# A change to a kernel

A Trainium2 kernel in Tile. Each change is traced through the code before it is run; then its result is given, and at the end why.

## The inputs

From the reference program:

~~~python
D_MODEL = 1024
BATCH = 1
SEQ = 512
DEPTH = 2
HALF = D_MODEL // 2
HGRN_HEADS = 4
HGRN_DIM = HALF // HGRN_HEADS
HGRN_CHUNK = 64
FOX_HEADS = 8
FOX_DIM = HALF // FOX_HEADS
LRU_WIDTH = HALF
LRU_BLOCKS = 8
LRU_BLOCK_DIM = LRU_WIDTH // LRU_BLOCKS
LRU_C = 8.0
CONV_WIDTH = 4
SB_HEADS = 8
SB_DIM = HALF // SB_HEADS
Q_BLOCK = 128
D_FF = -(-8 * D_MODEL // (3 * 256)) * 256
N_EVEN = (DEPTH + 1) // 2
N_ODD = DEPTH // 2
ALPHA = (2 * DEPTH) ** 0.25
BETA = (8 * DEPTH) ** -0.25
EVEN_IN = 7 * HALF + FOX_HEADS
ODD_IN = 2 * LRU_WIDTH + 3 * HALF
EPS = 1e-5
MLA_HEADS = 4
MLA_Q_LORA = 384
MLA_KV_LORA = 256
MLA_NOPE_DIM = 128
MLA_ROPE_DIM = 64
MLA_V_DIM = 128
MLA_WIDTH = MLA_HEADS * MLA_V_DIM
ROPE_THETA = 10000.0
MLSTM_HEADS = 4
MLSTM_HEAD_DIM = 64
MLSTM_WIDTH = MLSTM_HEADS * MLSTM_HEAD_DIM
MLSTM_CONV = 5
MLSTM_CHUNK = 64
FNET_GROUPS = 4
FNET_GROUP_DIM = 64
FNET_WIDTH = FNET_GROUPS * FNET_GROUP_DIM
MIX_WIDTH = MLA_WIDTH + MLSTM_WIDTH + FNET_WIDTH
def setup_inputs(seed=0):
    out = dict(first_inputs(seed))
    for name, value in second_inputs(seed + 1).items():
        if name != "x":
            out[name + "_2"] = value
    return out
def setup_inputs(seed=0):
    import zlib
    import numpy as np
    out = dict(_drawn_inputs(seed))
    spreads = {}
    factors = {'ev_fox_bf': 200.0,
     'hgrn_lb': 5.236,
     'ev_hgrn_norm_g': 8.0,
     'od_conv_b': 2.778,
     'od_gate_a_b': 8.0,
     'od_gate_x_b': 8.0,
     'ffn1_norm_2': 4.626,
     'mix_norm_2': 2.941,
     'mla_q_norm_2': 8.0,
     'mla_kv_norm_2': 8.0,
     'mlstm_conv_b_2': 3.094,
     'mlstm_i_bias_2': 8.0,
     'mlstm_head_norm_2': 22.623,
     'mlstm_skip_2': 8.0,
     'fnet_b_2': 14.085,
     'ffn2_norm_2': 6.132,
     'ple_gate_norm_2': 27.598,
     'ple_post_norm_2': 19.202,
     'final_norm_2': 21.867}
    for name, (base, spread) in spreads.items():
        noise = np.random.default_rng([zlib.crc32(name.encode()), seed]).standard_normal(out[name].shape)
        drawn = base * np.exp(spread * noise) if base else spread * noise
        out[name] = __import__('jax').numpy.asarray(drawn.astype(out[name].dtype))
    for name, factor in factors.items():
        out[name] = (out[name] * factor).astype(out[name].dtype)
    return out
~~~

## The kernel

This version passes the check below. Parts that the changes do not touch are left out, as marked.

~~~python
from contextlib import ExitStack
from itertools import chain, repeat
import numpy as np
import concourse.bass as bass
import concourse.tile as tile
from concourse import mybir
from concourse._compat import with_exitstack
F32 = mybir.dt.float32
F32R = mybir.dt.float32r
BF16 = mybir.dt.bfloat16
U8 = mybir.dt.uint8
I32 = mybir.dt.int32
# ... lines 13 to 15 left out
S = 512
D = 1024
# ... lines 18 to 22 left out
EPS2 = 1e-6
MAGIC = 12582912.0
LEVELS = (64, 32, 16, 8, 4, 2, 1)
HALF = (slice(0, 256), slice(256, 512))
# ... lines 27 to 127 left out
def pack_smalls(x):
    parts = {}
# ... lines 130 to 141 left out
        parts[n] = _cols(x[n + "_2"])
# ... lines 143 to 150 left out
    return where, np.ascontiguousarray(np.concatenate(list(parts.values()), axis=1))
def pack_blocks(x):
    parts = {"ga": _pair_blocks(x["od_gate_a_w"][0]), "gx": _pair_blocks(x["od_gate_x_w"][0])}
# ... lines 154 to 161 left out
    return where, np.ascontiguousarray(np.concatenate(list(parts.values()), axis=1))
def make_consts():
# ... lines 164 to 199 left out
    sc = 1.0 / np.sqrt(512.0 * 64.0)
# ... lines 201 to 205 left out
class K:
    def __init__(self, ctx, tc, aps, wwhere, swhere, bwhere, cwhere, debug=None):
        self.ctx, self.tc, self.nc = ctx, tc, tc.nc
        self.aps, self.ww, self.sw, self.bw, self.cw = aps, wwhere, swhere, bwhere, cwhere
# ... lines 210 to 214 left out
        self.wraw = P("wraw", 4)
        self.whl = P("whl", 3)
        self.tmp = P("tmp", 1)
        self.small = P("small", 1)
        self.mm = E(tc.tile_pool(name="mm", bufs=3, space=bass.MemoryType.PSUM))
        self.pss = E(tc.tile_pool(name="ps", bufs=2, space=bass.MemoryType.PSUM))
        self.pa = E(tc.tile_pool(name="pa", bufs=2, space=bass.MemoryType.PSUM))
        self.pc = E(tc.tile_pool(name="pc", bufs=1, space=bass.MemoryType.PSUM))
    def sc(self, name, i=0, n=1):
        o, _ = self.sw[name]
        return self.smalls[:, o + i:o + i + n]
    def cn(self, name):
        return self.cts[name]
    def load_consts(self, pool, names):
        o = self.cw[names[0]][0]
        n = sum(self.cw[k][1] for k in names)
        t = self.t("rsrow")[:, :n] if pool is None else pool.tile([128, n], F32, name="c_" + names[0])
        self.nc.gpsimd.dma_start(t, self.aps["consts"][:, o:o + n])
# ... lines 233 to 236 left out
    def as_bf16(self, pool, name):
        src = self.cn(name)
        t = pool.tile([128, src.shape[-1]], BF16, name="b_" + name)
        self.nc.vector.tensor_copy(t, src)
        return t
    def acc(self):
        return self.mm.tile([128, S], F32, tag="mm", name="mm")
    def ps(self, which):
        if which == "m":
            return self.acc()
        pool = {"s": self.pss, "a": self.pa, "c": self.pc}[which]
        return pool.tile([128, S], F32, tag="p" + which, name="p" + which)
    def t(self, tag):
        return self.tmp.tile([128, S], F32, tag=tag, name=tag, bufs=TMP[tag])
    def tap(self, name, ap):
        if self.debug is not None and name in self.debug:
            self.nc.sync.dma_start(self.debug[name], ap)
    def setup(self):
        nc, tc = self.nc, self.tc
        xT = self.aps["x"]
# ... lines 257 to 259 left out
        for cs in HALF:
            for i in range(8):
                nc.scalar.dma_start(self.h[i][:, cs], xT[i * 128:(i + 1) * 128, cs])
        n = self.aps["smalls"].shape[1]
        self.smalls = self.const.tile([128, n], F32, name="smalls")
        nc.scalar.dma_start(self.smalls, self.aps["smalls"])
        self.cts = {}
        self.load_consts(self.const, ["ident", "ca", "cb", "sel2", "selneg", "inv", "sgn"])
        for cs in HALF:
            for i in range(8):
                self.split(self.h[i][:, cs], self.xh[i][:, cs], self.xl[i][:, cs])
        self.ident = self.cn("ident")
        self.ones = self.const.tile([128, 128], F32, name="ones")
        nc.vector.memset(self.ones, 1.0)
        self.onesD = self.const.tile([128, 128], F32, name="onesD")
        nc.vector.memset(self.onesD, 1.0 / D)
# ... lines 276 to 279 left out
    def split(self, src, hi, lo, scale=None):
        nc = self.nc
        if scale is None:
            nc.scalar.copy(hi, src)
            nc.vector.tensor_tensor(lo, src, hi.bitcast(F32), op=ALU.subtract)
        else:
            nc.scalar.activation(hi, src, AF.Copy, scale=scale)
            nc.vector.scalar_tensor_tensor(lo, src, scale, hi.bitcast(F32), op0=ALU.mult, op1=ALU.subtract)
    def stack(self, st, lo, src, dup, scale=None):
        nc = self.nc
        lo = self.t("fh").bitcast(F32R) if lo is None else lo
        for e in range(2):
            r = slice(64 * e, 64 * e + 64)
            if scale is None:
                nc.scalar.copy(st[e][r], src[r])
            else:
                nc.scalar.activation(st[e][r], src[r], AF.Copy, scale=scale)
        for e in range(2):
            r = slice(64 * e, 64 * e + 64)
            if scale is None:
# ... lines 300 to 306 left out
    def wraw_load(self, name, i):
        off, n = self.ww[(name, i)]
        raw = self.wraw.tile([128, 1024], F32, tag="raw", name="raw")
        self.nc.sync.dma_start(raw[:, :n], self.aps["w"][off:off + 128 * n].rearrange("(p n) -> p n", p=128))
        return raw[:, :n]
    def wunit(self, name, i, tiles=None):
        raw = self.wraw_load(name, i)
        return self.wsplit(raw, tiles)
    def wsplit(self, raw, tiles=None):
        n = raw.shape[-1]
        if tiles is None:
            tiles = [self.whl.tile([128, 1024], F32R, tag=t, name=t) for t in ("whi", "wlo")]
        hi, lo = tiles[0][:, :n], tiles[1][:, :n]
        self.nc.scalar.copy(hi, raw)
        self.nc.vector.tensor_tensor(lo, raw, hi.bitcast(F32), op=ALU.subtract)
        return hi, lo
    def products(self, ps, w, xs):
        nc = self.nc
        n = len(xs)
        m = w[0].shape[-1] // n
        for k, (xh, xl) in enumerate(xs):
            wh, wl = (a[:, k * m:(k + 1) * m] for a in w)
            for i, (a, b) in enumerate(((wh, xh), (wh, xl), (wl, xh))):
                nc.tensor.matmul(ps[:m], a, b, start=(k == 0 and i == 0), stop=(k == n - 1 and i == 2))
    def gemm_halves(self, names):
        w = [self.wunit(*n) for n in names]
        ps = [self.acc() for _ in names]
        for cs in HALF:
            xs = [(a[:, cs], b[:, cs]) for a, b in self.xs]
            for a, o in zip(w, ps):
                self.products(o[:, cs], a, xs)
        return ps
    def gemm_steps(self, name, units, rhs, m=128, ps=None):
        nc = self.nc
        ps = self.acc() if ps is None else ps
        n = 3 * len(rhs)
        i = k = 0
        for idx, nk in units:
            hi, lo = self.wunit(name, idx)
# ... lines 346 to 354 left out
    def gemm_v_steps(self, name, nunits, per, width, lhs, first=0):
        nc = self.nc
        share = 512 // width
        banks = [self.acc() if i < 3 else self.ps("c") for i in range(4 // share)]
        ps = [banks[tb // share][:, tb % share * width:(tb % share + 1) * width] for tb in range(4)]
        nk = len(lhs)
        for u in range(nunits):
            hi, lo = self.wunit(name, first + u)
# ... lines 363 to 375 left out
    def finish(steps):
        while True:
            try:
                next(steps)
            except StopIteration as e:
                return e.value
    def gemm(self, *a, **k):
        return self.finish(self.gemm_steps(*a, **k))
    def gemm_v(self, *a, **k):
        return self.finish(self.gemm_v_steps(*a, **k))
    def stack_steps(self, w, name, i, tag, dup, scale=None):
        ps = yield from self.gemm_steps(name, ((i, 8),), self.xs)
# ... lines 388 to 392 left out
        nc.vector.scalar_tensor_tensor(v, v, -0.5, dst, op0=ALU.mult, op1=ALU.mult)
        nc.vector.tensor_tensor(v, v, dst, op=ALU.mult)
        nc.vector.scalar_tensor_tensor(dst, v, 1.5, dst, op0=ALU.add, op1=ALU.mult)
    def rows_from_sq(self, parts, denom, eps, out=None):
        nc = self.nc
        n = parts[0].shape[-1]
# ... lines 399 to 405 stand in the diff
        self.rsqrt(r, v)
        return r
    def sumsq(self, tiles):
        nc = self.nc
        acc = self.t("sqa")
        for i, x in enumerate(tiles):
            if i == 0:
                nc.scalar.activation(acc, x, AF.Square)
                continue
            sq = self.t("sq")
            nc.scalar.activation(sq, x, AF.Square)
            if i < len(tiles) - 1:
                nc.gpsimd.tensor_tensor(acc, acc, sq, op=ALU.add)
        return [acc, sq]
    def bound(self, ln=None, norm=None, kind="plain", defer=False):
        self.b_ln, self.b_norm, self.b_kind = ln, norm, kind
# ... lines 422 to 427 stand in the diff
        if m == 1:
            self.b_t = self.t("ft")
        if 1 <= m <= 5:
            nc.gpsimd.tensor_tensor(self.b_t, h[0] if m == 1 else self.b_t, h[m], op=ALU.add)
        if m == 5:
# ... lines 433 to 437 left out
    def take(self, m, half, src, scale=1.0):
        cs = HALF[half]
        x = self.h[m][:, cs]
        self.nc.vector.scalar_tensor_tensor(x, src, scale, x, op0=ALU.mult, op1=ALU.add)
        if self.b_ln is not None:
            if 1 <= m < 7:
                s = self.b_s[:, cs]
                (self.nc.vector if half else self.nc.gpsimd).tensor_tensor(s, self.h[0][:, cs] if m == 1 else s, x, op=ALU.add)
            self.square(m, half)
        else:
            self.square(m, half)
            if not self.b_defer:
                self.operand(m, half)
        if m == 7:
            if self.b_ln is None and self.b_defer:
                for k in (0, 4, 1, 5, 2, 6, 3, 7):
                    self.operand(k, half)
            self.done(half)
    def square(self, m, half):
        nc = self.nc
        cs = HALF[half]
        if m == 0:
            if half == 0:
                self.b_q = self.t("sqa")
            nc.scalar.activation(self.b_q[:, cs], self.h[m][:, cs], AF.Square)
# ... lines 463 to 469 stand in the diff
            return
        cs = HALF[half]
        g = None if self.b_norm is None else self.sc(self.b_norm[0], self.b_norm[1] * 8 + m)
        self.split(self.h[m][:, cs], self.xh[m][:, cs], self.xl[m][:, cs], scale=g)
    def done(self, half):
        nc = self.nc
        cs = HALF[half]
        h = self.h
        if self.b_ln is not None:
            mu, sq = self.ps("c")[:, :256], self.ps("s")[:, :256]
            nc.tensor.matmul(mu, self.onesD, self.b_s[:, cs], start=True, stop=False)
            nc.tensor.matmul(sq, self.onesD, self.b_q[:, cs], start=True, stop=False)
            nc.tensor.matmul(mu, self.onesD, h[7][:, cs], start=False, stop=True)
            nc.tensor.matmul(sq, self.onesD, self.b_last, start=False, stop=True)
            mus = self.t("ft")[:, cs]
            nc.scalar.copy(mus, mu)
# ... lines 486 to 489 left out
            r = self.t("fh")[:, cs]
            self.rsqrt(r, v)
            for m in range(8):
# ... lines 493 to 496 left out
                g, b = self.sc("lng", self.b_ln * 8 + m), self.sc("lnb", self.b_ln * 8 + m)
                if self.b_norm is None and not (self.b_kind == "seven" and half == 1 and m < 4):
# ... lines 499 to 502 left out
                else:
                    nc.scalar.activation(x, y, AF.Identity, scale=g, bias=b)
                if self.b_norm is not None:
                    self.operand(m, half)
                    self.square(m, half)
# ... lines 508 to 517 stand in the diff
    def xs(self):
        return list(zip(self.xh, self.xl))
    def out_halves(self, name, xs, nm, tiles, take):
        w = []
        for u in range(8 // nm):
            hi, lo = self.wunit(name, u, tiles(u))
            n = hi.shape[-1] // nm
            w += [(hi[:, k * n:(k + 1) * n], lo[:, k * n:(k + 1) * n]) for k in range(nm)]
        for half in range(2):
            for m in range(8):
                ps = self.acc()[:, :256]
                self.products(ps, w[m], [(a[:, HALF[half]], b[:, HALF[half]]) for a, b in xs])
                take(m, half, ps)
    def seven_operands(self, fp, rest):
        nc = self.nc
        L, R = HALF
        th, tl = [], []
        for j in range(4):
            if self.b_norm is None:
                xa, xb = self.h[j], self.h[j + 4]
            else:
                xa, xb = self.t("fa"), self.t("fa")
                for x, m in ((xa, j), (xb, j + 4)):
                    nc.vector.tensor_scalar(x, self.h[m], self.sc(self.b_norm[0], self.b_norm[1] * 8 + m), None, op0=ALU.mult)
            t1 = self.t("fh")[:, :256]
            tt = fp.tile([128, 3, 256], F32, name="tt", bufs=2)
            nc.vector.tensor_tensor(t1, xa[:, R], xa[:, L], op=ALU.subtract)
            nc.vector.tensor_tensor(tt[:, 0, :], xb[:, R], t1, op=ALU.subtract)
            nc.gpsimd.tensor_tensor(tt[:, 1, :], xb[:, R], xa[:, R], op=ALU.subtract)
            nc.gpsimd.tensor_tensor(tt[:, 2, :], xb[:, L], tt[:, 0, :], op=ALU.subtract)
            self.split(t1, self.xh[j][:, R], self.xl[j][:, R])
            a, b = (rest.tile([128, 3, 256], F32R, name=f"t{n}{j}") for n in "hl")
            self.split(tt, a, b)
            th.append(a)
            tl.append(b)
        part = lambda k0, cs: [(self.xh[k][:, cs], self.xl[k][:, cs]) for k in range(k0, k0 + 4)]
        late = lambda n: [(th[k][:, n, :], tl[k][:, n, :]) for k in range(4)]
        return {1: part(0, L), 2: part(4, L), 3: part(4, R), 5: part(0, R), 6: late(0), 7: late(1), 4: late(2)}
    def pair_steps(self, fp, name, q, x, tag):
# ... lines 557 to 560 left out
        s12, s34 = (fp.tile([128, 1024], F32, tag="sums", name="sums", bufs=2) for _ in range(2))
# ... lines 562 to 568 left out
        w4 = self.wsplit(a22, [fp.tile([128, 512], F32R, name=f"a22{n}", bufs=2) for n in "hl"])
        lo, hi = (lambda w: [a[:, :512] for a in w]), (lambda w: [a[:, 512:] for a in w])
        w = {1: lo(w1), 2: hi(w1), 5: lo(w2), 6: hi(w2), 7: lo(w3), 3: hi(w3), 4: w4}
        L, R = HALF
        o = fp.tile([128, 4, 256], F32, tag=tag, name=tag, bufs=2)
        a, b = self.ps("s"), self.ps("a")
        self.products(a[:, L], w[1], x[1])
        self.products(b[:, L], w[2], x[2])
        yield
        self.products(a[:, R], w[5], x[5])
        cc = self.t("fh").rearrange("p (n c) -> p n c", n=2)
        nc.scalar.copy(cc, a.rearrange("p (n c) -> p n c", n=2))
        self.products(b[:, R], w[6], x[6])
        nc.vector.tensor_tensor(o[:, 0:3:2, :], b.rearrange("p (n c) -> p n c", n=2), cc[:, 0:1, :].to_broadcast([128, 2, 256]), op=ALU.add)
        c = self.ps("s")
        self.products(c[:, L], w[3], x[3])
        self.products(c[:, R], w[7], x[7])
        nc.vector.tensor_tensor(o[:, 1:4:2, :], c.rearrange("p (n c) -> p n c", n=2), o[:, 2:3, :].to_broadcast([128, 2, 256]), op=ALU.add)
        d = self.ps("a")
        self.products(d[:, L], w[4], x[4])
        nc.vector.tensor_tensor(o[:, 2, :], o[:, 3, :], d[:, L], op=ALU.add)
        nc.gpsimd.tensor_tensor(o[:, 1:4:2, :], o[:, 1:4:2, :], cc[:, 1:2, :].to_broadcast([128, 2, 256]), op=ALU.add)
        return o.rearrange("p (m n) c -> p m (n c)", m=2)
    def ffn(self, names, scale, nxt):
        nc, tc = self.nc, self.tc
        g, u, d = names
# ... lines 595 to 601 stand in the diff
                for i in range(n):
                    wh, wl = self.wunit(d, 4 * c + i)
                    for j in range(8 // n):
                        m = i * (8 // n) + j
                        ps = self.acc()
                        cols = slice(j * n * 128, (j + 1) * n * 128)
                        self.products(ps, (wh[:, cols], wl[:, cols]), hidden(c))
                        if nxt.get("ln") is not None:
                            nc.vector.scalar_tensor_tensor(self.h[m], self.h[m], ALPHA if c == 0 else 1.0, ps, op0=ALU.mult, op1=ALU.add)
                        else:
                            nc.vector.scalar_tensor_tensor(self.h[m], ps, scale, self.h[m], op0=ALU.mult, op1=ALU.add)
                        if c == 3 and nxt.get("ln") is not None:
                            self.shift_take(m)
# ... lines 615 to 624 stand in the diff
                    next(su)
                a = self.finish(sg)
                b = self.finish(su)
                if rs is not None:
                    rb = rs.rearrange("p (o c) -> p o c", o=1).to_broadcast([128, 2, 512])
                    nc.gpsimd.tensor_tensor(a, a, rb, op=ALU.mult)
                nc.scalar.activation(a, a, AF.Silu)
                if rs is not None:
                    nc.gpsimd.tensor_tensor(a, a, rb, op=ALU.mult)
                nc.vector.tensor_tensor(b, a, b, op=ALU.mult)
                hh[q], hl[q] = (fp.tile([128, 2, S], F32R, name=f"h{n}", bufs=3) for n in "hl")
                self.split(b, hh[q], hl[q])
                if q == 10:
                    rest.close()
                elif q % 2 == 0 and q:
# ... lines 640 to 642 left out
            wp = rest.enter_context(tc.tile_pool(name="ffnw", bufs=1, side="right"))
            tiles = lambda u: [wp.tile([128, 1024], F32R, name=f"w{n}{u}") for n in "hl"]
            w4, w2 = [], []
            for i in range(4):
                wh, wl = self.wunit(d, 16 + i, tiles(i) if i == 3 else None)
                w4 += [(wh[:, j * 512:(j + 1) * 512], wl[:, j * 512:(j + 1) * 512]) for j in range(2)]
            for i in range(2):
                wh, wl = self.wunit(d, 20 + i, tiles(4 + i))
                w2 += [(wh[:, j * 256:(j + 1) * 256], wl[:, j * 256:(j + 1) * 256]) for j in range(4)]
            for half, cs in enumerate(HALF):
                for m in range(8):
                    ps = self.acc()[:, :256]
                    self.products(ps, w4[m], hidden(4, cs))
                    x = self.h[m][:, cs]
                    nc.vector.scalar_tensor_tensor(x, ps, scale, x, op0=ALU.mult, op1=ALU.add)
                for m in range(8):
                    ps = self.acc()[:, :256]
                    self.products(ps, w2[m], hidden(5, cs))
                    self.take(m, half, ps, scale)
            rest.close()
    def res_add(self, m, ps):
        self.nc.vector.tensor_tensor(self.h[m], self.h[m], ps, op=ALU.add)
    def lower_bounds(self, p, w):
        nc = self.nc
        lb3 = self.sc("lb", 0, 12).rearrange("p (r t) -> p r t", r=3)
# ... lines 668 to 684 left out
    def mixer_even(self, nxt):
        nc, tc = self.nc, self.tc
        with ExitStack() as st:
            p = st.enter_context(tc.tile_pool(name="even", bufs=1))
            w = st.enter_context(tc.tile_pool(name="evenw", bufs=2))
# ... lines 690 to 704 left out
            for hd in range(4):
                ps = fa[hd] if hd < 2 else self.gemm("fa", ((hd, 8),), self.xs)
# ... lines 707 to 714 left out
            for hd in range(4):
                ps = self.gemm("qa", ((hd, 8),), self.xs)
                q = p.tile([128, S], F32, name=f"qT{hd}")
                nc.scalar.copy(q, ps)
                qT.append(q)
            with tc.manual_schedule(engines={mybir.EngineType.PE}):
# ... lines 721 to 725 left out
                def values(name, v):
                    ps = yield from self.gemm_v_steps(name, 4, 2, 512, self.xs)
                    for tb in range(4):
                        nc.scalar.copy(v[:, tb, :], ps[tb])
                def decay():
                    psf = yield from self.gemm_steps("fb", ((0, 8),), self.xs, m=8)
# ... lines 732 to 739 left out
                def gate(hd):
                    ps = yield from self.gemm_steps("ga", ((hd, 8),), self.xs)
                    g = self.t("fa")
                    nc.scalar.activation(g, ps, AF.Silu)
                    o = qT[hd]
                    sq = self.t("sq")
                    nc.scalar.activation(sq, o, AF.Square)
                    r = self.rows_from_sq([sq], 128, EPS1)
                    nc.vector.scalar_tensor_tensor(o, o, self.sc("hng"), r, op0=ALU.mult, op1=ALU.mult)
                    nc.vector.tensor_tensor(o, o, g, op=ALU.mult)
                    self.tap(f"ya{hd}", o)
                def first_out():
                    for hd in range(4):
                        self.split(qT[hd], yh[hd], yl[hd])
                    self.bound(**nxt)
                    for m in range(8):
                        ps = yield from self.gemm_steps("ev_oa", ((m, 4),), self.xs[:4])
# ... lines 757 to 760 left out
                for n, _ in enumerate(chain(values("ia", va), decay(), pair(0), values("vb", vb))):
                    if n % 4 == 3:
                        next(hs, None)
# ... lines 764 to 766 left out
                fill = chain(pair(1), gate(0), pair(2), gate(1), pair(3), gate(2), gate(3), repeat(None, 9), first_out())
                self.finish(self.pipeline(self.fox_steps(w, prep, vb, c3, foxb, yb), 32, 2, hs, fill, 3))
                self.finish(fill)
            for pr in range(4):
                self.split(yb[pr], yh[4 + pr], yl[4 + pr])
        self.second_out("ev_ob", self.xs[4:])
    def second_out(self, name, xs):
        with self.tc.tile_pool(name="tail", bufs=1, side="right") as p:
            self.out_halves(name, xs, 2, lambda u: [p.tile([128, 1024], F32R, name=f"w{n}") for n in "hl"] if u == 3 else None, self.take)
# ... lines 776 to 892 left out
        live = {}
# ... lines 894 to 914 left out
    def transposed(self, pt, x, n):
# ... lines 916 to 919 left out
        nc.scalar.copy(pt[:, :n * 128], tp[:, :n * 128])
# ... lines 921 to 928 left out
    def block_diag(self, pool, name, nt):
# ... lines 930 to 933 left out
        src = self.aps["blocks"]
# ... lines 935 to 937 left out
    def mixer_odd(self, nxt):
        nc, tc = self.nc, self.tc
        with ExitStack() as st:
            p = st.enter_context(tc.tile_pool(name="odd", bufs=1))
            w = st.enter_context(tc.tile_pool(name="oddw", bufs=2))
# ... lines 943 to 947 left out
            lam = self.sc("lam", 0, 4)
# ... lines 949 to 971 left out
            with tc.manual_schedule(engines={mybir.EngineType.PE}):
# ... lines 973 to 977 left out
                def conv(t):
                    ps = xr[t] if t < 2 else (yield from self.gemm_steps("xr", ((t, 8),), self.xs))
                    x = self.t("ft")
                    nc.scalar.copy(x, ps)
                    c = xc[t]
                    nc.vector.tensor_scalar(c, x, self.sc("ocw", 3 * 4 + t), self.sc("ocb", t), op0=ALU.mult, op1=ALU.add)
                    for j in range(3):
                        d = 3 - j
                        nc.vector.scalar_tensor_tensor(c[:, d:], x[:, :S - d], self.sc("ocw", j * 4 + t), c[:, d:], op0=ALU.mult, op1=ALU.add)
                    yield
                def lru():
                    for t in range(4):
                        for bd, bias, o in ((bda, "gab", r_[t]), (bdx, "gxb", i_[t])):
                            ps = self.ps("s")
                            nc.tensor.matmul(ps, bd[:, t, :], xc[t], start=True, stop=True)
                            nc.scalar.activation(o, ps, AF.Sigmoid, bias=self.sc(bias, t))
# ... lines 994 to 998 left out
                    for t in range(4):
                        u = r_[t]
                        dn = self.t("fh")
# ... lines 1002 to 1009 left out
                def values():
                    ps = yield from self.gemm_v_steps("vd", 4, 2, 512, self.xs)
                    for tb in range(4):
                        nc.scalar.copy(vd[:, tb, :], ps[tb])
# ... lines 1014 to 1017 left out
                def gate(t):
                    ps = yield from self.gemm_steps("gr", ((t, 8),), self.xs)
                    nc.scalar.copy(r_[t], ps)
                def first_out():
# ... lines 1022 to 1025 left out
                    for t in range(4):
                        self.split(a_[t], yh[t], yl[t])
                    yield from repeat(None, 12)
                    self.bound(**nxt)
                    for m in range(8):
                        ps = yield from self.gemm_steps("od_oa", ((m, 4),), self.xs[:4])
# ... lines 1032 to 1036 left out
                side = lru()
                for n, _ in enumerate(chain(pair(0), values())):
                    if n % 4 == 3:
                        next(side, None)
                for _ in side:
                    pass
                yd = [p.tile([128, S], F32, tag=f"xc{t}", name=f"yd{t}") for t in range(4)]
                fill = chain(pair(1), gate(0), pair(2), gate(1), gate(2), pair(3), gate(3), first_out())
                self.finish(self.pipeline(self.stick_steps(w, prep, vd, sbb, yd), 32, 2, side, fill, 3))
                self.finish(fill)
            for pr in range(4):
                self.split(yd[pr], yh[4 + pr], yl[4 + pr])
        self.second_out("od_ob", self.xs[4:])
    def stick_steps(self, w, prep, vd, sbb, yd):
        nc = self.nc
        live = {}
        def first(j, fill):
            pr, e, b = j // 8, j // 4 % 2, j % 4
            while pr not in prep:
                next(fill)
# ... lines 1057 to 1072 left out
        def third(j):
            pr, e, b = j // 8, j // 4 % 2, j % 4
            self.weighted(yd[pr], vd, 2 * pr + e, e, b, live.pop(j))
            if j % 8 == 7:
                self.tap(f"yd{pr}", yd[pr])
        return first, second, third
# ... lines 1079 to 1090 stand in the diff
            nc.gpsimd.tensor_tensor(x, x, t, op=ALU.subtract)
        def add_scaled(x, y, c):
            nc.gpsimd.tensor_scalar(t, y, c, None, op0=ALU.mult)
            nc.gpsimd.tensor_tensor(x, x, t, op=ALU.add)
        for e in (24, 16, 8, 0):
            turn = _turns(e)
            chi = float(np.round(turn * 65536.0) / 65536.0)
            clo = float(np.float32(turn - chi))
            nc.gpsimd.tensor_scalar(q, a, float(2.0 ** -e), MAGIC, op0=ALU.mult, op1=ALU.add)
            nc.gpsimd.tensor_scalar(q, q, -MAGIC, None, op0=ALU.add)
            add_scaled(a, q, -float(2 ** e))
            add_scaled(f, q, clo)
            nc.gpsimd.tensor_scalar(q, q, chi, None, op0=ALU.mult)
# ... lines 1104 to 1119 stand in the diff
        nc.gpsimd.tensor_scalar(self.sinT, self.sinT, self.cn("sgn"), None, op0=ALU.mult)
    def rope(self, dst, x, swapped, tag="fa"):
        nc = self.nc
        t = self.t(tag)
        nc.vector.tensor_tensor(t, swapped, self.sinT, op=ALU.mult)
        nc.vector.tensor_tensor(dst, x, self.cosT, op=ALU.mult)
        nc.vector.tensor_tensor(dst, dst, t, op=ALU.add)
    def conv5(self, x, i, t, c):
        nc = self.nc
        col = lambda j: self.sc("mlstm_conv_w", (i * 5 + j) * 2 + t)
# ... lines 1130 to 1134 left out
    def mixer2(self, i, nxt):
        nc, tc = self.nc, self.tc
        with ExitStack() as st:
            p = st.enter_context(tc.tile_pool(name="m2", bufs=1))
# ... lines 1139 to 1144 left out
            rs = self.b_rs
            st.enter_context(tc.manual_schedule(engines={mybir.EngineType.PE}))
            def proj(name, k, tag, p=p, ps=None):
                if ps is None:
                    ps = yield from self.gemm_steps(name, ((k, 8),), self.xs)
                t = p.tile([128, S], F32, tag=tag, name=tag)
                nc.vector.tensor_tensor(t, ps, rs, op=ALU.mult)
# ... lines 1152 to 1155 left out
            sp = st.enter_context(ExitStack())
            mp = sp.enter_context(tc.tile_pool(name="mlstm", bufs=1))
            with tc.tile_pool(name="gates", bufs=1, side="right") as gp:
# ... lines 1159 to 1162 left out
                next(gates)
                for t in range(2):
                    self.conv5(mx[t], i, t, xc[t])
                    nc.scalar.activation(xc[t], xc[t], AF.Silu, bias=self.sc("mlstm_conv_b", i * 2 + t))
# ... lines 1167 to 1169 left out
                for tb in range(4):
                    nc.tensor.transpose(tp[:, tb * 128:(tb + 1) * 128], rs[:, tb * 128:(tb + 1) * 128], self.ident)
                rst = p.tile([128, 4], F32, name="rst")
                nc.scalar.copy(rst, tp.rearrange("p (t c) -> p t c", t=4)[:, :, 0])
# ... lines 1174 to 1178 left out
                ps = self.gemm_v(f"mv{i}", 2, 4, 256, self.xs)
# ... lines 1180 to 1182 left out
                fin.append(proj_now(f"fin{i}", 1, "fin1"))
                mo = [proj_now(f"mo{i}", 0, "mo0", mp)]
                (gcol, em), rows = self.finish(gates)
                mo.append(proj_now(f"mo{i}", 1, "mo1", mp))
            for k, x in enumerate(cq):
                self.split(x, xh[k], xl[k])
            lp = st.enter_context(tc.tile_pool(name="mla", bufs=1, side="right"))
# ... lines 1190 to 1192 left out
            for k, x in enumerate(ckv):
                self.split(x, xh[3 + k], xl[3 + k])
# ... lines 1195 to 1206 left out
            for j in range(5):
                next(first)
                if j < 2:
                    next(heads)
# ... lines 1211 to 1213 left out
            fp = st.enter_context(tc.tile_pool(name="mlaw", bufs=1))
            def first_out():
                for t in range(2):
                    self.split(xc[t], xh[1 + t], xl[1 + t])
                yield from self.fnet(fp, i, fin)
# ... lines 1219 to 1223 left out
            late.append(chain(self.mla_maps(fp, i, 2, mla), self.mla_maps(fp, i, 3, mla), first_out()))
# ... lines 1225 to 1229 left out
    def relay(queue):
        while True:
            if queue:
                next(queue[0], None)
            yield
    def latent_norm(self, tiles, name, i, dim):
        nc = self.nc
        n = len(tiles)
        r = self.rows_from_sq(self.sumsq(tiles), dim, EPS2)
        for k, x in enumerate(tiles):
            nc.vector.scalar_tensor_tensor(x, x, self.sc(name, i * n + k), r, op0=ALU.mult, op1=ALU.mult)
    def mlstm_gates(self, pool, p, i, krx):
# ... lines 1242 to 1246 left out
        self.log_sigmoid_rows(lf, krx[32:48, :], self.sc(f"fbias{i}")[:16], 16)
        gm = p.tile([128, S], F32, name="g_m")
        nc.gpsimd.memset(gm, 0.0)
        for d in range(2):
            rv = (lambda a: a) if d == 0 else (lambda a: a[:, ::-1])
            one = self.t("fh")[:16]
# ... lines 1253 to 1257 left out
            g = self.t("fh")[:16]
            nc.vector.scalar_tensor_tensor(g, krx[0:16, :], self.sc(f"ib{i}")[:16], fl, op0=ALU.add, op1=ALU.subtract)
# ... lines 1260 to 1262 left out
            for b in (0, 1, 2, 3) if d == 0 else (3, 2, 1, 0):
                sl = slice(b * 128, (b + 1) * 128)
                nc.vector.tensor_tensor_scan(rv(G[:, sl]), rv(g[:, sl]), rv(g[:, sl]), 0.0 if carry is None else carry, op0=ALU.max, op1=ALU.max)
# ... lines 1266 to 1273 left out
            for s in range(4):
                run = None
                for tb in range(s, 4) if d == 0 else range(s, -1, -1):
                    sl = slice(tb * 128, (tb + 1) * 128)
                    if run is None:
# ... lines 1279 to 1286 left out
            hi, t = self.t("fh").bitcast(F32R), self.t("fh")
            nc.scalar.copy(hi, R)
# ... lines 1289 to 1315 left out
    def mlstm_steps(self, w, i, qk, mv, xc, mfb, gcol, em, rows, mo):
        nc = self.nc
        live, outs, late = {}, {}, {}
        hm = {}
        def first(j, fill):
# ... lines 1321 to 1328 left out
            for d in range(2):
# ... lines 1330 to 1338 left out
                a.append(x)
# ... lines 1340 to 1343 left out
        def third(j):
            h, s = j // 4, j % 4
            if s == 0:
                outs[h] = self.ps("c"), self.acc()
# ... lines 1348 to 1357 left out
            for d in range(2):
# ... lines 1359 to 1366 left out
                else:
                    t = self.t("fh").rearrange("p (t c) -> p t c", t=4)[:, :, 0:64]
                    nc.vector.tensor_tensor(t, o4[:, :, 0:64], db, op=ALU.mult)
                    nc.vector.tensor_tensor(y, y, t, op=ALU.add)
            if h % 2:
                t = h // 2
                hn = self.mlstm_norm(w, hm[t])
                late.setdefault(j + 4, []).append(lambda: self.mlstm_finish(i, t, hn, xc[t], mo[t]))
        def rest():
# ... lines 1376 to 1378 left out
        first.rest = rest
        return first, second, third
    def mlstm_norm(self, w, hm):
# ... lines 1382 to 1386 left out
        nc.vector.tensor_scalar(v, v, 1.0 / 64.0, EPS2, op0=ALU.mult, op1=ALU.add)
# ... lines 1388 to 1390 left out
    def mlstm_finish(self, i, t, hn, xc, mo):
# ... lines 1392 to 1396 left out
        nc.scalar.activation(x, tp, AF.Copy, scale=self.sc("mlstm_head_norm", i * 2 + t))
        nc.vector.scalar_tensor_tensor(xc, xc, self.sc("mlstm_skip", i * 2 + t), x, op0=ALU.mult, op1=ALU.add)
        nc.vector.tensor_tensor(xc, xc, mo, op=ALU.mult)
        self.tap(f"ym{i}{t}", xc)
    def mla_key(self, lp, krx, mla):
        nc = self.nc
        kd = self.acc()
        nc.tensor.matmul(kd, self.cn("dup")[64:128, :], krx[64:128, :], start=True, stop=True)
        ks = self.acc()
        nc.tensor.matmul(ks, self.cn("permd")[64:128, :], krx[64:128, :], start=True, stop=True)
        kr = self.t("ft")
        self.rope(kr, kd, ks)
        mla["kh"], mla["kl"] = (lp.tile([128, S], F32R, name=f"kr{n}") for n in "hl")
        self.split(kr, mla["kh"], mla["kl"])
    def mla_queries(self, i, mla):
        nc = self.nc
        mla["t"] = []
        for k in range(2):
            ps = self.gemm(f"uqr{i}", ((k, 3),), self.xs[:3])
            t = self.t("ft")
            nc.scalar.copy(t, ps)
            mla["t"].append(t)
    def mla_rest(self, p, lp, i, mla):
        nc = self.nc
        mla["qr"] = []
        for k in range(2):
            ps = self.acc()
            nc.tensor.matmul(ps, self.cn("perm"), mla["t"][k], start=True, stop=True)
            t = self.t("fa")
            self.rope(t, mla["t"][k], ps, "fh")
# ... lines 1427 to 1430 left out
        for k in range(2):
            ps = yield from self.gemm_v_steps(f"ukv{i}", 1, 2, 256, self.xs[3:5], k)
            for tb in range(4):
                nc.scalar.copy(v[:, tb, 256 * k:256 * k + 256], ps[tb])
    def mla_maps(self, lp, i, h, mla):
        for name, k, xs in (("q", 3, self.xs[:3]), ("k", 2, self.xs[3:5])):
            ps = yield from self.gemm_steps(f"u{name}n{i}", ((h, k),), xs)
            hi, lo = (lp.tile([128, S], F32R, name=f"{name}n{n}", bufs=2) for n in "hl")
            nc = self.nc
            nc.scalar.copy(hi, ps)
# ... lines 1441 to 1443 left out
    def mla_steps(self, mla):
        nc = self.nc
        scale = 192.0 ** -0.5
        live = {}
        def first(j, fill):
            h, b = j // 4, j % 4
            while ("k", h) not in mla:
                next(fill)
# ... lines 1452 to 1464 left out
        def third(j):
# ... lines 1466 to 1472 left out
            nc.scalar.copy(self.xh[k][:, sl], o[:, 0:128])
            nc.vector.tensor_tensor(self.xl[k][:, sl], o[:, 0:128], self.xh[k][:, sl].bitcast(F32), op=ALU.subtract)
        return first, second, third
    def fnet(self, p, i, fin):
        nc = self.nc
        bdw = self.block_diag(p, f"fw{i}", 2)
        cs = [self.cn("c64"), self.cn("s64")]
        dft = p.tile([128, 1281], F32, name="dft")
        nc.sync.dma_start(dft, self.aps["dft"])
        tab, alt = dft[:, :1024].rearrange("p (b s) -> p b s", b=2), dft[:, 1024:]
        for t in range(2):
            z = fin[t]
            ab, mid = self.acc(), self.ps("c")
            nc.tensor.matmul(mid[:, :128], cs[0], z[:, 256:384], start=True, stop=True)
            for a in range(2):
                f = self.t("fh")[:, :256]
                nc.vector.tensor_tensor(f[:, 1:256], z[:, 1:256], z[:, 257:512][:, ::-1], op=(ALU.add, ALU.subtract)[a])
                if a == 0:
                    nc.scalar.copy(f[:, 0:1], z[:, 0:1])
# ... lines 1492 to 1497 left out
            nc.scalar.copy(abs_, ab.rearrange("p (k c) -> p k c", c=128))
# ... lines 1499 to 1501 left out
            eo = self.acc()
# ... lines 1503 to 1507 left out
            y = self.t("ft")
            nc.scalar.copy(y[:, 0:257:256], e[:, 0:257:256])
# ... lines 1510 to 1513 left out
            ps = self.acc()
            nc.tensor.matmul(ps, bdw[:, t, :], y, start=True, stop=True)
            z = self.t("fa")
            nc.vector.tensor_scalar(z, ps, self.sc("fnet_b", i * 2 + t), None, op0=ALU.add)
            self.tap(f"yf{i}{t}", z)
            self.split(z, self.xh[3 + t], self.xl[3 + t])
# ... lines 1520 to 1555 stand in the diff
                self.nc.sync.dma_start(self.debug[name][i * 128:(i + 1) * 128, :], self.h[i])
    def run(self, out):
        self.out = out
        self.setup()
        self.mixer_even(dict(ln=0, kind="seven"))
        self.taph("ln0a")
        self.ffn(("a_g0", "a_u0", "a_d0"), 1.0, dict(ln=1))
        self.taph("ln0b")
        self.mixer_odd(dict(ln=2, kind="seven"))
        self.taph("ln1a")
        tab = self.ctx.enter_context(self.tc.tile_pool(name="rope", bufs=1))
        self.cosT = tab.tile([128, S], F32, name="cosT")
        self.sinT = tab.tile([128, S], F32, name="sinT")
        self.ffn(("a_g1", "a_u1", "a_d1"), 1.0, dict(ln=3, norm=("ffn1_norm", 0), kind="seven"))
        self.taph("ln1b")
        for i in range(2):
            self.ffn((f"b1_g{i}", f"b1_u{i}", f"b1_d{i}"), 0.5, dict(norm=("mix_norm", i)))
            self.taph(f"f1_{i}")
            self.mixer2(i, dict(norm=("ffn2_norm", i), kind="seven"))
# ... lines 1575 to 1577 left out
            self.ple(i, dict(norm=("ffn1_norm", 1), kind="seven") if i == 0 else dict(norm=("fin_norm", 0), kind="out"))
# ... lines 1579 to 1607 left out
def kernel_body(ctx, tc, aps, wheres, out, debug=None):
    k = K(ctx, tc, aps, *wheres, debug=debug)
    k.run(out)
def kernel(**inputs):
# ... lines 1612 to 1615 left out
    feeds, aps = {}, {}
    for n, a in arrays.items():
        feeds[f"in_{n}"] = a
        aps[n] = nc.dram_tensor(f"in_{n}", a.shape, mybir.dt.from_np(a.dtype), kind="ExternalInput").ap()
    out = nc.dram_tensor("out_0", (D, S), F32, kind="ExternalOutput").ap()
    with tile.TileContext(nc, schedule_with_timeline_sim=True) as tc:
        kernel_body(tc, aps, wheres, out)
    r = _run(nc, [feeds], core_ids=[0])
    return np.ascontiguousarray(r.results[0]["out_0"].T)[None]
~~~

## The check

Each version is built for the chip and then run in the instruction-level simulator with its race detector on. The run must end, and the outputs must be finite and agree with the reference within bounds. A version can fail by a data race, a semaphore race, a deadlock, NaN or inf, wrong values, a read of memory that it has not written, or a refusal by the build. The simulator fills memory that was never written with NaN and refuses most reads of bytes that still belong to an earlier tile. Tile gives a tile its slot at its first write; tiles of one tag take their slots in the order in which the code first writes them, while other ready work may be reordered; a deadlock over slots is found when the kernel is built.

## Change 1, to the kernel above

~~~diff
--- before.py
+++ after.py
@@ -399,7 +399,7 @@
         ps = self.ps("c")[:, :n]
         ones = self.onesD if denom == D else self.ones
         for i, q in enumerate(parts):
-            nc.tensor.matmul(ps, ones, q, start=(i == 0), stop=(i == len(parts) - 1))
+            nc.tensor.matmul(ps[:, n - q.shape[-1]:], ones, q, start=(i == 0), stop=(i == len(parts) - 1))
         v = self.t("rsa")[:, :n]
         nc.vector.tensor_scalar(v, ps, 1.0 if denom == D else 1.0 / denom, eps, op0=ALU.mult, op1=ALU.add)
         r = self.t("rsrow")[:, :n] if out is None else out
@@ -422,6 +422,7 @@
         self.b_rs, self.b_defer = None, defer
         self.b_s = self.t("ft") if ln is not None else None
         self.b_q = None
+        self.b_joint = ln is None and kind == "seven"
     def shift_take(self, m):
         nc = self.nc
         h = self.h
@@ -463,7 +464,7 @@
             return
         self.b_last = self.t("sq")[:, cs]
         nc.scalar.activation(self.b_last, self.h[m][:, cs], AF.Square)
-        if m < 7:
+        if m < 7 or half == 0 and self.b_joint:
             nc.gpsimd.tensor_tensor(self.b_q[:, cs], self.b_q[:, cs], self.b_last, op=ALU.add)
     def operand(self, m, half):
         if self.b_kind == "out" or self.b_kind == "seven" and half == 1 and m < 4:
@@ -508,10 +509,13 @@
         if self.b_norm is not None:
             if half == 0:
                 self.b_rs = self.t("rsrow")
-            self.rows_from_sq([self.b_q[:, cs], self.b_last], D, EPS2, out=self.b_rs[:, cs])
+            if not self.b_joint:
+                self.rows_from_sq([self.b_q[:, cs], self.b_last], D, EPS2, out=self.b_rs[:, cs])
+            elif half == 1:
+                self.rows_from_sq([self.b_q, self.b_last], D, EPS2, out=self.b_rs)
         if self.b_kind == "out":
             for m in range(8):
-                y = self.t("ft")[:, cs]
+                y = self.b_y[m][:, cs]
                 nc.vector.scalar_tensor_tensor(y, h[m][:, cs], self.sc(self.b_norm[0], m), self.b_rs[:, cs], op0=ALU.mult, op1=ALU.mult)
                 (nc.sync if m % 2 else nc.scalar).dma_start(self.out[m * 128:(m + 1) * 128, cs], y)
     @property
@@ -595,7 +599,8 @@
         rs = self.b_rs
         with tc.tile_pool(name="ffn", bufs=1) as fp:
             rest = ExitStack()
-            x = self.seven_operands(fp, rest.enter_context(tc.tile_pool(name="ffnx", bufs=1, side="right")))
+            xp = rest.enter_context(tc.tile_pool(name="ffnx", bufs=1, side="right"))
+            x = self.seven_operands(fp, xp)
             hh, hl = {}, {}
             def down(c):
                 n = len(CHUNKS[c]) * 2
@@ -615,10 +620,9 @@
             def hidden(c, cs=slice(None)):
                 return [(hh[q][:, k, cs], hl[q][:, k, cs]) for q in CHUNKS[c] for k in range(2)]
             for q in range(NF // 2):
-                if g == "a_g1" and q == 1:
-                    self.rope_tables(fp)
-                if g == "a_g1" and q == 8:
-                    self.rope_sines()
+                if g == "a_g1" and q:
+                    rope = self.rope_tables(xp) if q == 1 else rope
+                    next(rope, None)
                 sg, su = self.pair_steps(fp, g, q, x, "og"), self.pair_steps(fp, u, q, x, "ou")
                 if q == 0:
                     next(sg)
@@ -1079,12 +1083,13 @@
     def rope_tables(self, pool):
         nc, tc = self.nc, self.tc
         a, f, t, q = (pool.tile([128, 128], F32, name=f"rope{k}") for k in range(4))
-        pi_ = pool.tile([128, 128], I32, name="rope_p")
+        pi_ = self.t("fh")[:, :128].bitcast(I32)
         for g in range(4):
             nc.gpsimd.dma_start(pi_[32 * g:32 * g + 32, :], self.aps["pos"][:, g * 128:(g + 1) * 128].to_broadcast([32, 128]))
         nc.gpsimd.tensor_copy(a, pi_)
         nc.gpsimd.tensor_scalar(a, a, self.cn("inv"), None, op0=ALU.mult)
         nc.gpsimd.memset(f, 0.0)
+        yield
         def wrap(x):
             nc.gpsimd.tensor_scalar(t, x, MAGIC, None, op0=ALU.add)
             nc.gpsimd.tensor_scalar(t, t, -MAGIC, None, op0=ALU.add)
@@ -1104,16 +1109,17 @@
             wrap(q)
             nc.gpsimd.tensor_tensor(f, f, q, op=ALU.add)
             wrap(f)
+            yield
         add_scaled(f, a, float(1.0 / (2.0 * np.pi)))
         wrap(f)
         nc.gpsimd.tensor_scalar(a, f, 0.25, None, op0=ALU.add)
         wrap(a)
+        yield
         for src, dst in ((f, self.sinT), (a, self.cosT)):
             for r in range(4):
                 for g in range(4):
                     nc.gpsimd.tensor_copy(dst[32 * r:32 * r + 32, g * 128:(g + 1) * 128], src[32 * g:32 * g + 32, :])
-    def rope_sines(self):
-        nc = self.nc
+            yield
         two_pi = 6.283185
         for dst in (self.sinT, self.cosT):
             nc.scalar.activation(dst, dst, AF.Sin, scale=two_pi)
@@ -1520,36 +1526,52 @@
             yield
     def ple(self, i, nxt):
         nc, tc = self.nc, self.tc
-        with tc.tile_pool(name="ple", bufs=1) as p:
-            ph, pl = [], []
-            for k in range(2):
-                x = p.tile([128, S], F32, name=f"p{k}")
-                nc.sync.dma_start(x, self.aps["p"][i, k * 128:(k + 1) * 128, :])
-                a = p.tile([128, S], F32R, name=f"ph{k}")
-                b = p.tile([128, S], F32R, name=f"pl{k}")
-                self.split(x, a, b)
-                ph.append(a)
-                pl.append(b)
-            e = []
+        rs = self.b_rs
+        with tc.tile_pool(name="ple", bufs=1, side="right") as p:
+            w = []
             for m in range(8):
-                ps = self.gemm(f"plep{i}", ((m, 2),), list(zip(ph, pl)))
-                t = p.tile([128, S], F32, name=f"e{m}")
-                nc.scalar.copy(t, ps)
-                e.append(t)
-            re = self.rows_from_sq(self.sumsq(e), D, EPS2)
-            for m in range(8):
-                nc.vector.scalar_tensor_tensor(e[m], e[m], self.sc("ple_post_norm", i * 8 + m), re, op0=ALU.mult, op1=ALU.mult)
-            rs = self.b_rs
+                tiles = [p.tile([128, 1024], F32R, name=f"w{n}{m}") for n in "hl"] if m > 2 else None
+                w.append(self.wunit(f"pleg{i}", m, tiles))
+            e = self.b_y = [p.tile([128, S], F32, name=f"e{m}") for m in range(8)]
             self.bound(**nxt, defer=True)
-            def take(m, half, ps):
+            def gate(m, half, t):
                 cs = HALF[half]
-                t = self.t("ft")[:, cs]
+                ps = self.acc()[:, :256]
+                self.products(ps, w[m], [(a[:, cs], b[:, cs]) for a, b in self.xs])
                 nc.vector.tensor_tensor(t, ps, rs[:, cs], op=ALU.mult)
                 nc.scalar.activation(t, t, AF.Sigmoid)
-                nc.gpsimd.tensor_tensor(t, t, e[m][:, cs], op=ALU.mult)
+            def take(m, half, t):
+                nc.gpsimd.tensor_tensor(t, t, e[m][:, HALF[half]], op=ALU.mult)
                 self.take(m, half, t)
-            tiles = lambda u: [p.tile([128, 1024], F32R, name=f"w{n}{u}") for n in "hl"] if u > 2 else None
-            self.out_halves(f"pleg{i}", self.xs, 1, tiles, take)
+            with tc.tile_pool(name="ple1", bufs=1, side="right") as q:
+                g = [q.tile([128, 256], F32, name=f"g{m}") for m in range(8)]
+                for m in range(3):
+                    gate(m, 0, g[m])
+                ph, pl = [], []
+                for k in range(2):
+                    x = q.tile([128, S], F32, name=f"p{k}")
+                    nc.sync.dma_start(x, self.aps["p"][i, k * 128:(k + 1) * 128, :])
+                    a = q.tile([128, S], F32R, name=f"ph{k}")
+                    b = q.tile([128, S], F32R, name=f"pl{k}")
+                    self.split(x, a, b)
+                    ph.append(a)
+                    pl.append(b)
+                for m in range(8):
+                    ps = self.acc()
+                    wp = self.wunit(f"plep{i}", m, [q.tile([128, 256], F32R, name=f"wp{n}", bufs=2) for n in "hl"])
+                    self.products(ps, wp, list(zip(ph, pl)))
+                    nc.scalar.copy(e[m], ps)
+                for m in range(3, 8):
+                    gate(m, 0, g[m])
+                re = self.rows_from_sq(self.sumsq(e), D, EPS2)
+                for m in range(8):
+                    for cs in HALF:
+                        nc.vector.scalar_tensor_tensor(e[m][:, cs], e[m][:, cs], self.sc("ple_post_norm", i * 8 + m), re[:, cs], op0=ALU.mult, op1=ALU.mult)
+                    take(m, 0, g[m])
+            for m in range(8):
+                t = self.t("ft")[:, HALF[1]]
+                gate(m, 1, t)
+                take(m, 1, t)
     def taph(self, name):
         if self.debug is not None and name in self.debug:
             for i in range(8):
~~~

### Trace

1. The hunks in order:
   - `rows_from_sq`: each matmul now targets the last `q.shape[-1]` columns of `ps`, the first n columns of the "c" PSUM tile.
   - `bound`: adds `b_joint = ln is None and kind == "seven"`.
   - `square`: for joint bounds, m = 7 of half 0 is also added into `b_q`.
   - `done`: joint bounds compute `b_rs` once, at half 1. The "out" kind writes into `b_y[m]` instead of tag "ft".
   - `ffn`: names the right-side pool `xp` and drives `rope_tables(xp)` as a generator.
   - `rope_tables`: `pi_` comes from tag "fh", yields are added, and `rope_sines` is merged in.
   - `ple`: new pools "ple" and "ple1" on the right, gate weights first, `g`, `e`, `wp` tiles, half 0 reordered.

2. `rows_from_sq` with unequal parts. The joint call passes `[self.b_q, self.b_last]`, of 512 and 256 columns. n = 512; i = 0 writes `ps[:, 0:]` with start, and i = 1 writes `ps[:, 256:]` without start and with stop. The right half has its bits set by the first matmul, so the second adds. The Trainium skill's PSUM page says a matmul without the first flag adds where the bit is set, and that the last flag has no effect on hardware. Columns 0:256 get one product, fully written. For equal parts the offset is n - n = 0, so other calls keep their target.
   Is anything missing on the left? Step 3 decides it.

3. Sum of squares, joint. Half 0: m = 0 writes `b_q[:, 0:256]`; m = 1..6 add; m = 7 adds too, by `m < 7 or half == 0 and self.b_joint`. Half 1: m = 0 writes `b_q[:, 256:512]`, m = 1..6 add, m = 7 stays in `b_last` at `cs` = 256:512. The left thus holds eight squares in `b_q`, and the right holds seven plus `b_last` aligned to columns 256:. Both halves of `b_q` are written before the matmul reads them. The count is right.

4. Which bounds are joint? `ffn2_norm` with kind "seven" from `mixer2`, and `ffn1_norm` 1 from `ple(0)`. `mix_norm` has kind "plain", `fin_norm` has "out", and those with `ln` are excluded, so the per-half path stays for them. `b_rs` for a joint bound is made by `self.t("rsrow")` at half 0 but first written at half 1. Is it read in between? The printed readers are `rs = self.b_rs` in `ffn`, `mixer2` and `ple`, after both halves, and the "out" loop, which is not joint. No early read.

5. "rsrow" slots in `ple`. The order of first writes is old `rs`, then `re`, then the new `b_rs`. `re` is last read by the scaling of e[7], which precedes `take(7, 0, g[7])` and so `done(0)`. `rs` is read until `gate(7, 1)`. That order of writes and lifetimes is the one of the old loop for "out"; for the joint case `b_rs` is written only after `rs` is dead. No new cycle.

6. The rope generator. D_FF = 2816 gives 11 pairs, q = 0..10. Calls happen at q = 1..10, ten of them. Yields: one after `memset(f, 0.0)`, four in the e loop, one after `wrap(a)`, two in the copy loop; that is 8. The ninth call, q = 9, runs the two Sin activations and the sign multiply and ends; at q = 10 `next(rope, None)` returns None. `rest.close()` comes at q == 10, after the last use of `rope0..3` at q = 8. `nc` is bound at the top of the generator, so the merged tail has it. `rope` is bound at q == 1 before any other use.

7. `pi_ = self.t("fh")[:, :128].bitcast(I32)`: four 32-partition DMAs cover all 128 partitions, then `tensor_copy(a, pi_)` reads it in the same generator step. The bitcast keeps 4 bytes, and no DMA cast is introduced. The "fh" tile is not held across a yield, so it cannot block `cc` for long.

8. Space in `ffn`: `rope_p` (0.5 KiB) leaves, and 2 KiB moves from left to right. The total falls.

9. Space in `ple`. Pool p: five pairs of 4 KiB weights = 40, `e` 16, together 56 KiB. Pool q: `g` 8, x 4, `ph`/`pl` 8, `wp` two tags of two 1 KiB = 4, together 24 KiB. Sum 80 KiB against 68 before. Does it fit? In the passing `ffn` with the same outer pools, fp holds at least tt 6, sums 8, a22 8, og and ou 16, hh and hl 24 = 62, while ffnx holds 24: 86 KiB at once. 80 is below that. The pools nest on the right and close in reverse order; all p tiles are created before q opens.

10. Weight slots: w[0..2] take the three slots of whi/wlo until `gate(2, 1)`. Does anything ask for a fourth meanwhile? `plep` passes its own tiles `wp`, and w[3..7] go to p. Those 256-column tiles match a unit of two 128-wide k blocks, so `products` gets m = 128. Raw slots free after each split. No wait on a held slot closes into a cycle.

11. Order in half 0. All eight `gate(m, 0, ·)` read `xh[:, 0:256]` before `take(7, 0, ·)`, whose deferred `operand` overwrites that half. `gate(m, 1)` reads only columns 256:512, untouched by then. `rs` was captured before `bound`. g[m] is written whole by the vector multiply, then Sigmoid, then read by GpSimd; all in SBUF, so GpSimd sees no PSUM. e[m] is written by `scalar.copy` before `sumsq(e)`, scaled in both halves, and read by `take`.

12. "sqa" and "sq": `sumsq(e)` finishes its use in the `rows_from_sq` matmuls before `take(0, 0)` asks for `b_q`. The order of first writes is unchanged.

13. "out" into `b_y`: `done(0)` overwrites `e[m][:, 0:256]` after every half-0 `take` has read it; columns 256: remain for half 1. `done(1)` overwrites the right half after `take(7, 1)`. The DMA reads of one half are disjoint from the vector writes of the other, and p stays open past both. Only `ple(1)` has kind "out", and it sets `b_y` itself before any take. Tile orders the overlapping accesses.

14. Weighing. No space, slot, race or value fault follows. The riskiest new access is the read of the whole "c" bank after a second matmul that covers only columns 256:512, with the stop flag on it alone; `ps[:, n - q.shape[-1]:]` with the eighth left square already in `b_q` closes its values. What remains is the unseen slot counts in `TMP` and the partial stop. The forecast is that the version passes.

Verdict before the run: it passes the check (chance of passing: 85 in 100).

### Result

The version passed the check.

## Why change 1 passed

A near version deadlocked:

~~~text
DeadlockException: Deadlock detected!
Tile whi_24024 (needed by I-24026, InstTensorCopy from kernel.py::320) is waiting for a slot of tag 'whi' (without tag= or offset=, a tile's tag is its name) of pool 'whl' (bufs=3); all of that tag's slots are held by whi_23728, whi_23734, whi_23740.
Tile raw_24078 (needed by I-24079, InstDMACopy from kernel.py::310) is waiting for a slot of tag 'raw' (without tag= or offset=, a tile's tag is its name) of pool 'wraw' (bufs=4); all of that tag's slots are held by raw_24022, raw_24036, raw_24050, raw_24064.
If the tiles on a line above must be live at the same time, raise bufs= for their tag or give some of them another tag.
[cut]
~~~

From that version to this one (the hunks that bear on the fault; 7 others are left out):

~~~diff
--- before.py
+++ after.py
@@ -1529,5 +1533,5 @@
                 tiles = [p.tile([128, 1024], F32R, name=f"w{n}{m}") for n in "hl"] if m > 2 else None
                 w.append(self.wunit(f"pleg{i}", m, tiles))
-            e = [p.tile([128, S], F32, name=f"e{m}") for m in range(8)]
+            e = self.b_y = [p.tile([128, S], F32, name=f"e{m}") for m in range(8)]
             self.bound(**nxt, defer=True)
             def gate(m, half, t):
@@ -1554,9 +1558,14 @@
                     pl.append(b)
                 for m in range(8):
-                    ps = self.gemm(f"plep{i}", ((m, 2),), list(zip(ph, pl)))
+                    ps = self.acc()
+                    wp = self.wunit(f"plep{i}", m, [q.tile([128, 256], F32R, name=f"wp{n}", bufs=2) for n in "hl"])
+                    self.products(ps, wp, list(zip(ph, pl)))
                     nc.scalar.copy(e[m], ps)
+                for m in range(3, 8):
+                    gate(m, 0, g[m])
                 re = self.rows_from_sq(self.sumsq(e), D, EPS2)
                 for m in range(8):
-                    nc.vector.scalar_tensor_tensor(e[m], e[m], self.sc("ple_post_norm", i * 8 + m), re, op0=ALU.mult, op1=ALU.mult)
+                    for cs in HALF:
+                        nc.vector.scalar_tensor_tensor(e[m][:, cs], e[m][:, cs], self.sc("ple_post_norm", i * 8 + m), re[:, cs], op0=ALU.mult, op1=ALU.mult)
                     take(m, 0, g[m])
             for m in range(8):
~~~

The easiest place to break is the set of three slots of tag "whi" in pool "whl". In `ple`, `if m > 2 else None` sends the gate weights `w[0]` to `w[2]` there, and each is read again in half 1 by `gate(m, 1, t)`. The near version then called `self.gemm(f"plep{i}", ...)`, whose `wunit` takes a fourth pair from the same tags.

Its message fits: whi_24024, needed by I-24026, waits while whi_23728, whi_23734 and whi_23740 hold all three slots. These are likely `w[0]` to `w[2]`; the message does not name the units. The half-1 products that would free them come later and use "mm" PSUM tiles, which are first written in code order, behind the plep ones. So the wait closes into a cycle. The four raw slots are likely plep loads waiting behind that split.

This version passes `[q.tile([128, 256], F32R, name=f"wp{n}", bufs=2) for n in "hl"]` to `wunit`, so plep asks for no "whi" or "wlo" slot. The kernel before the change also ran plep through `self.gemm`, but there `out_halves` loaded the gate weights only afterwards. The rule is the message's: a tile waits for a slot of its tag until a holder is released.

The trace in hindsight. The forecast was right. Step 10 decided it: it asked who requests a fourth slot while `w[0..2]` hold three, and closed it with the `wp` tiles. Step 14 ranked the PSUM bank read as riskiest, but the near version's run points to step 10's slots.

Recounted: 8 yields, 56 + 24 = 80 KiB against 68, and 62 + 24 = 86 KiB in `ffn`.

Step 5 rested on a comparison with the old loop; step 14 left open the slot counts in `TMP`, which is left out, and the partial stop. The pass settles the first for the build, and the second for the simulator only; no chip run is shown.

To carry over. When weights are loaded early and kept in rotating slots for a later pass, count the slots of that tag; where the kept ones hold them all and their last use comes behind a load placed between, give that load its tiles from elsewhere or raise `bufs=`.
